# A change to a kernel

A Trainium2 kernel in raw Bass. Each change is traced through the code before it is run; then its result is given, and at the end why.

## The inputs

From the reference program:

~~~python
D_MODEL = 1024
BATCH = 1
SEQ = 512
DEPTH = 2
DEC_BATCH = 8
DEC_SEQ = 1
PAST_LEN = 1024
PAGE_SIZE = 128
N_MIXERS = 2
N_CONV_LAYERS = (DEPTH + 1) // 2
N_ATTN_LAYERS = DEPTH // 2
SC_WIDTH = 3
GROUPS = ((128, 1), (512, 4), (2048, 16))
N_GROUPS = len(GROUPS)
H_SLOT = 8
HEAD_DIM = 64
ATTN_WIDTH = H_SLOT * HEAD_DIM
QKV_WIDTH = N_GROUPS * 3 * ATTN_WIDTH
N_BUCKETS = 32
MAX_DISTANCE = 2048
QB = 128
D_FF = 2816
FFN_CONV_WIDTH = 3
EPS = 1e-6
SCALE = HEAD_DIM ** -0.5
NEG = -1e30
kernel_name = 'hybrid_shortconv_dilated_swa_convffn_step'
_drawn_inputs = setup_inputs
def setup_inputs(seed: int = 0) -> dict:
    key = jax.random.key(seed)
    ks = jax.random.split(key, 24)
    def nrm(k, shape, scale):
        return scale * jax.random.normal(k, shape, jnp.float32)
    buf = [min(win, PAST_LEN) for win, _ in GROUPS]
    return {
        'x_prompt': nrm(ks[0], (BATCH, SEQ, D_MODEL), 1.0),
        'x_sample': nrm(ks[1], (DEC_BATCH, DEC_SEQ, D_MODEL), 1.0),
        'state_sc_conv': nrm(ks[2], (N_CONV_LAYERS, DEC_BATCH, SC_WIDTH - 1, D_MODEL), 1.0),
        'cache_kv_d1': nrm(ks[3], (N_ATTN_LAYERS, DEC_BATCH, buf[0], 2, H_SLOT, HEAD_DIM), 1.0),
        'cache_kv_d4': nrm(ks[4], (N_ATTN_LAYERS, DEC_BATCH, buf[1], 2, H_SLOT, HEAD_DIM), 1.0),
        'cache_kv_d16': nrm(ks[5], (N_ATTN_LAYERS, DEC_BATCH, buf[2], 2, H_SLOT, HEAD_DIM), 1.0),
        'state_ffn_conv': nrm(ks[6], (DEPTH, DEC_BATCH, FFN_CONV_WIDTH - 1, D_FF), 1.0),
        'norm_mix': 1.0 + nrm(ks[7], (DEPTH, D_MODEL), 0.02),
        'norm_ffn': 1.0 + nrm(ks[8], (DEPTH, D_MODEL), 0.02),
        'sc_w_in': nrm(ks[9], (N_CONV_LAYERS, D_MODEL, 3 * D_MODEL), D_MODEL ** -0.5),
        'sc_conv_w': nrm(ks[10], (N_CONV_LAYERS, SC_WIDTH, D_MODEL), SC_WIDTH ** -0.5),
        'sc_w_out': nrm(ks[11], (N_CONV_LAYERS, D_MODEL, D_MODEL), D_MODEL ** -0.5),
        'attn_w_qkv': nrm(ks[12], (N_ATTN_LAYERS, D_MODEL, QKV_WIDTH), D_MODEL ** -0.5),
        'attn_q_norm': 1.0 + nrm(ks[13], (N_ATTN_LAYERS, HEAD_DIM), 0.02),
        'attn_k_norm': 1.0 + nrm(ks[14], (N_ATTN_LAYERS, HEAD_DIM), 0.02),
        'attn_w_out': nrm(ks[15], (N_ATTN_LAYERS, ATTN_WIDTH, D_MODEL), ATTN_WIDTH ** -0.5),
        'rel_bias': nrm(ks[16], (N_BUCKETS, N_GROUPS * H_SLOT), 0.5),
        'ffn_w_gate': nrm(ks[17], (DEPTH, D_MODEL, D_FF), D_MODEL ** -0.5),
        'ffn_w_up': nrm(ks[18], (DEPTH, D_MODEL, D_FF), D_MODEL ** -0.5),
        'ffn_conv_w': nrm(ks[19], (DEPTH, FFN_CONV_WIDTH, D_FF), FFN_CONV_WIDTH ** -0.5),
        'ffn_conv_b': nrm(ks[20], (DEPTH, D_FF), 0.02),
        'ffn_w_down': nrm(ks[21], (DEPTH, D_FF, D_MODEL), D_FF ** -0.5),
    }
def setup_inputs(seed=0):
    import zlib
    import numpy as np
    out = dict(_drawn_inputs(seed))
    spreads = {}
    factors = {'attn_q_norm': 8.0, 'attn_k_norm': 4.128, 'ffn_conv_b': 5.049}
    for name, (base, spread) in spreads.items():
        noise = np.random.default_rng([zlib.crc32(name.encode()), seed]).standard_normal(out[name].shape)
        drawn = base * np.exp(spread * noise) if base else spread * noise
        out[name] = __import__('jax').numpy.asarray(drawn.astype(out[name].dtype))
    for name, factor in factors.items():
        out[name] = (out[name] * factor).astype(out[name].dtype)
    return out
~~~

## The kernel

This version passes the check below. Parts that the changes do not touch are left out, as marked.

~~~python
import math
from contextlib import ExitStack
import numpy as np
import concourse.bass as bass
from concourse import mybir
F32 = mybir.dt.float32
F32R = mybir.dt.float32r
ALU = mybir.AluOpType
ACT = mybir.ActivationFunctionType
AX_X = mybir.AxisListType.X
P = 128
D = 1024
DK = D // P
SEQ = 512
NS = 8
HALF = 260
HP = SEQ // 2
HS = NS // 2
FF = 2816
FK = FF // P
# ... lines 21 to 24 left out
NG = 3
# ... lines 26 to 35 left out
BIG = 3.0e38
EPS = 1e-6
SCALE = DH ** -0.5
NCLS = 4
CW = SEQ + 2 + 3 * NS
CO = CW - 2
QB = P // NCLS
ALL_CUT = HALF // 2
CUT = HP // 2
T0W = 2 * P + NCLS
# ... lines 46 to 52 stand in the diff
NPC = 7 * DK + 8 * FK
def t5_bucket(dist):
    exact = NB // 2
    n = np.asarray(dist, dtype=np.float32)
# ... lines 57 to 78 left out
class Stage:
# ... lines 80 to 84 left out
    def chunk(self, it, c):
        return it * self.per_body + (self.chunk0 + c)
    def tile(self, it, t):
        return it * self.tiles_per_body + (self.tile0 + t)
    def loads(self, it, c):
        s = c % 4
        return it * (16 * self.slot_per_body[s]) + 16 * (self.loads0[s] + c // 4 + 1)
# ... lines 92 to 94 left out
class Gated:
# ... lines 96 to 98 left out
        for it in range(FK // 2):
            self.starts.append(self.starts[-1] + (6 if it in PAIRED else 4))
    def chunk(self, it, c):
        return self.chunk0 + self.starts[it] + c
    def tile(self, it, t):
        return self.tile0 + 4 * it + t
    def loads(self, it, s):
        return 16 * (self.loads0[s] + it + 1)
    def place(self, old):
        it, c = divmod(old, 4)
# ... lines 109 to 111 left out
class Chain:
    def __init__(self, eng, sem):
        self.eng, self.sem, self.base = eng, sem, 0
        self.it, self.per, self.local = 0, 0, 0
    def begin(self, it=0, per=0):
        self.it, self.per, self.local = it, per, 0
    def after(self, ins):
        ins.then_inc(self.sem, 1)
        self.local += 1
        self.eng.wait_ge(self.sem, self.it * self.per + (self.base + self.local))
# ... lines 122 to 124 left out
def build(nc, x_prompt, x_sample, state_sc, cache1, cache4, cache16, state_ffn, norm_mix, norm_ffn, sc_w_in,
# ... lines 126 to 134 left out
    with ExitStack() as ctx:
        def sb(name, shape, dt=F32):
            return ctx.enter_context(nc.sbuf_tensor(name, shape, dt))
        def sem(name):
            return ctx.enter_context(nc.semaphore(name))
        x = sb("x", [P, DK, 2, HALF])
        with ExitStack() as same:
            h_both = same.enter_context(nc.sbuf_tensor("h_both", [P, 2, DK, 2, HALF], F32R))[:]
# ... lines 143 to 145 left out
        ssq = sb("ssq", [P, 2, HALF])
        wraw = sb("wraw", [P, 4, DK, P])
        wh = [sb(f"wh{s}", [P, DK, P], F32R) for s in range(2)]
        wl = [sb(f"wl{s}", [P, DK, P], F32R) for s in range(2)]
# ... lines 150 to 156 left out
        sv = sb("sv", [P, CO])
        sq = sv[:, 0:2 * HALF].rearrange("p (h n) -> p h n", h=2)
        with ExitStack() as same:
            s12 = same.enter_context(nc.sbuf_tensor("s12", [P, DK, P], F32))[:]
        y32 = sb("y32", [P, 2, HALF])
        t1 = sb("t1", [P, 2, HALF])
        params = sb("params", [P, NPC])
# ... lines 164 to 166 left out
        newh_tok = sb("newh_tok", [P, 4 * P])
# ... lines 168 to 176 left out
        with ExitStack() as same:
            same.enter_context(nc.sbuf_tensor("ahead_of_ring", [P, (FK - 4) * 2 * HALF], F32))
            ring = same.enter_context(nc.sbuf_tensor("ring", [P, 2, DK, P], F32R))[:]
        with ExitStack() as same:
            same.enter_context(nc.sbuf_tensor("ahead_of_sums", [P, (FK + 12) * 2 * HALF], F32))
            h_sums = same.enter_context(nc.sbuf_tensor("h_sums", [P, 2, 2, KH, 2, HALF], F32R))[:]
# ... lines 183 to 185 left out
        yf = big[:, 0:FK * 2 * HALF].rearrange("p (f h n) -> p f h n", f=FK, h=2)
        gained_x = yf[:, 10:10 + DK]
        raw_sums = yf[:, 2:2 + DK].rearrange("p (j k) h n -> p j k h n", j=2)
# ... lines 189 to 216 left out
        acc = ctx.enter_context(nc.psum_tensor("acc", [P, 2, 2, 512], F32))
        M = ctx.enter_context(nc.psum_tensor("M", [P, 2, 512], F32))
        N = ctx.enter_context(nc.psum_tensor("N", [P, 2, 512], F32))
        chunk_loaded = [sem(f"chunk_loaded{s}") for s in range(4)]
        hi_done = sem("hi_done")
        split_done = sem("split_done")
        chunk_used = sem("chunk_used")
        acc_free = sem("acc_free")
# ... lines 225 to 245 left out
        low_kept = sem("low_kept")
        set_sum = sem("set_sum")
# ... lines 248 to 261 left out
        y_ready = sem("y_ready")
# ... lines 263 to 331 left out
        sums_ready = sem("sums_ready")
        part_done = sem("part_done")
        snap = sem("snap")
        gx_ready = sem("gx_ready")
        t_sum = sem("t_sum")
        t_hi = sem("t_hi")
        t_lo = sem("t_lo")
        out_done = sem("out_done")
# ... lines 340 to 345 left out
        S_IN, S_OUT, S_GU0, S_DN0, S_QKV, S_WO, S_GU1, S_DN1 = stages
        DN_CUT = ((0, 8), (8, 15), (15, 22))
# ... lines 348 to 658 left out
        def _(pool):
# ... lines 660 to 681 left out
            def used(n):
# ... lines 683 to 704 left out
        GAIN = (PC_MIX, PC_FFN, PC_MIX + DK, PC_FFN + DK)
# ... lines 706 to 713 left out
        def paired(a, b, cut):
            lo, hi = ((0, cut), (cut, HALF))[b]
            return a[:, :, lo:hi].rearrange("p h n -> p n h")
# ... lines 717 to 737 left out
        def cut2(a):
            return a.rearrange("p h (b n) -> p h b n", b=2)
# ... lines 740 to 752 left out
        KEYS = {4: (0, 0), 7: (0, 1), 0: (1, 2)}
        def qkv_bank(cc):
            return M[:] if cc == 7 else acc[:, 1] if cc in (1, 3, 5, 8) else acc[:, 0]
        YOFF = (0, NP_)
# ... lines 757 to 779 stand in the diff
            act.dma_start(xs_in, x_sample.rearrange("b s (k p) -> (b s k) p", p=P)).then_inc(xs_arrived, 16)
            act.dma_start(mix_rows, norm_mix.rearrange("l (k p) -> (l k) p", p=P)).then_inc(mix_rows_in, 16)
            act.dma_start(rows[0:2 * DK, 0, :], norm_ffn.rearrange("l (k p) -> (l k) p", p=P)) \
# ... lines 783 to 785 left out
            def split_hi(st, it, c):
                k = split_tiles(st, it, c)
                act.wait_ge(chunk_loaded[c % 4], st.loads(it, c))
                nc.scalar.activation(wh[c % 2][:, 0:k], wraw[:, c % 4, 0:k], ACT.Copy).then_inc(hi_done, 1)
# ... lines 790 to 799 left out
            def gained(norm, m, n):
# ... lines 801 to 804 left out
                nc.scalar.activation(hh[:, bass.ds(m, 1)], x[:, bass.ds(m, 1)], ACT.Copy,
                                     scale=params[:, bass.ds(m + c, 1)]).then_inc(h_ready, 1)
# ... lines 807 to 810 left out
            def rms(norm, early=None):
                if norm:
                    act.wait_ge(ssq_ready, (norm + 1) * DK + 1)
                    nc.scalar.activation(sq_high, ssq[:], ACT.Copy).then_inc(ssq_hi, 1)
                if early:
                    early()
                act.wait_ge(ms_ready, 2 * norm + 1)
                src, dst = (by_half(N), cut2(r[:])) if norm else (N[:, :, 0:HALF], r[:])
                nc.scalar.activation(dst, src, ACT.Ln, bias=small[:, 7:8]).then_inc(ms_ready, 1)
                act.wait_ge(ms_ready, 2 * norm + 2)
                nc.scalar.activation(r[:], r[:], ACT.Exp, scale=-0.5).then_inc(r_ready, 1)
            def conv_act(v, f, hist, keep, nk, wcol, bcol):
# ... lines 823 to 828 left out
                if bcol is None:
                    nc.scalar.activation(cv[:], u[:, 0:CO], ACT.Copy,
                                         scale=params[:, bass.ds(f + wcol, 1)]).then_inc(c0_ready, 1)
                else:
                    nc.scalar.activation(cv[:], u[:, 0:CO], ACT.Identity, bias=params[:, bass.ds(f + bcol, 1)],
                                         scale=params[:, bass.ds(f + wcol, 1)]).then_inc(c0_ready, 1)
                k = newh[:, 0:18 * nk].rearrange("p (x f) -> p x f", f=nk)[:, :, bass.ds(f, 1)]
                nc.scalar.activation(k[:, 0:16].rearrange("p (b w) o -> p b (w o)", w=2), u_rows[:, :, 1:3], ACT.Copy)
                nc.scalar.activation(k[:, 16:18].rearrange("p w o -> p (w o)"), u[:, SEQ:SEQ + 2],
                                     ACT.Copy).then_inc(rows_kept, 1)
            def y_hi(n, slot):
# ... lines 840 to 853 stand in the diff
                nc.scalar.activation(hh[:, m, :, 0:HP], x_bank(m), ACT.Copy,
                                     scale=params[:, PC_MIX + m:PC_MIX + m + 1]).then_inc(h_ready, 1)
            def x_copy(m):
                act.wait_ge(hl_ready, m + 1)
                nc.scalar.activation(x[:, m, :, 0:HP], x_bank(m), ACT.Copy).then_inc(x_act, 1)
            act.wait_ge(half_loaded, 16)
            nc.scalar.activation(wh[0][:, 0:DK // 2], wraw[:, 0, 0:DK // 2], ACT.Copy).then_inc(hi_first, 1)
# ... lines 861 to 863 left out
            act.wait_ge(chunk_loaded[0], 16)
            nc.scalar.activation(wh[0][:, DK // 2:DK], wraw[:, 0, DK // 2:DK], ACT.Copy).then_inc(hi_done, 1)
# ... lines 866 to 899 left out
            ch.end()
            def ffn(layer, gu, dn, norm, v0, y0, x0, next_norm):
                pc = PC_L[layer]
                def conv(f):
# ... lines 904 to 911 stand in the diff
                    act.wait_ge(conv_done, 2 * it + i + (v0 + 1))
                    keep_low(gu, it, c, bank, u_prompt)
                def keep_up(it, i):
                    act.wait_ge(y_ready, 2 * it + i + y0)
                    keep_low(gu, it, 2 * i + 1, acc[:, 1], y32[:])
                def y_high(f):
                    act.wait_ge(y_ready, f + y0 + 1)
                    nc.scalar.activation(yl_r[:, f], yf[:, f], ACT.Copy).then_inc(yh_ready, 1)
                def first_gates():
                    conv(0)
                    step(gu, 0, 1)
                    silu(0)
                    keep_up(0, 0)
# ... lines 925 to 937 stand in the diff
                    silu(0)
                    step(gu, 0, 3)
# ... lines 940 to 991 stand in the diff
                        step(gu, it, 2 * i)
                        conv(f)
                        for g in SPLIT_N[it][i]:
                            y_high(g)
                        silu(f)
                        keep_up(it, i)
                        step(gu, it, 2 * i + 1)
                ch.begin()
                if layer:
                    nc.scalar.preload_act_table(ACT.Silu)
                    opened_gates()
# ... lines 1003 to 1012 stand in the diff
                if next_norm is not None:
                    step(dn, 0, 0)
                rows_out(layer)
                def down(it, last, done=0):
                    for c in range(12):
                        if c >= done:
                            step(dn, it, c, last)
                        if c % 3 == 2 and next_norm is not None:
                            m = it * 4 + c // 3
                            gained(next_norm, m, m + x0)
# ... lines 1023 to 1030 left out
            def rows_out(layer):
# ... lines 1032 to 1035 left out
                for j in range(4):
                    lo, hi = j * nt, (j + 1) * nt
                    if lo < ns:
                        n = min(hi, ns) - lo
                        act.dma_start(srows[lo:lo + n, :], newh_tok[0:n, j * P:(j + 1) * P]).then_inc(out_done, 16)
                    if hi > ns:
                        a = max(lo, ns)
                        act.dma_start(prows[a - ns:hi - ns, :], newh_tok[a - lo:nt, j * P:(j + 1) * P]) \
                            .then_inc(out_done, 16)
            for c in range(8):
# ... lines 1046 to 1048 left out
                if c == 1:
                    act.wait_ge(rows_tok, 1)
                    act.dma_start(s_sc.rearrange("l b w (k p) -> (l b w k) p", p=P), newh_tok[:, 0:P]) \
                        .then_inc(out_done, 16)
                    act.dma_start(p_sc.rearrange("l b w (k p) -> (l b w k) p", p=P), newh_tok[0:16, P:2 * P]) \
# ... lines 1054 to 1060 stand in the diff
            rms(1, first_gate)
            nc.scalar.preload_act_table(ACT.Silu)
            ffn(0, S_GU0, S_DN0, 1, DK, DK, 2 * DK, 2)
            ch.begin()
            def exp_unit(n, h2):
                act.wait_ge(neg_ready, 2 * n + h2 + 1)
                nc.scalar.activation(lg[h2], lg[h2], ACT.Exp, bias=small[:, 8 * h2 + 1:8 * h2 + 2], scale=-1.0,
                                     accum_out=small[:, 8 * h2 + 2:8 * h2 + 3]).then_inc(e_ready, 1)
            def scale_unit(n):
                act.wait_ge(inv_sum, n + 1)
                nc.scalar.activation(lg[1], lg[1], ACT.Copy, scale=small[:, 11:12]).then_inc(p_ready1, 1)
            def pt_copy(n, bank, h2):
                act.wait_ge(pt_ready, 2 * n + h2 + 1)
                nc.scalar.activation(pt[h2], bank[:, h2, :], ACT.Copy).then_inc(pt_kept, 1)
# ... lines 1075 to 1102 left out
            def pair_y(pair):
                act.wait_ge(o_kept, pair * NCLS + NCLS)
                dst = yh_r[:, pair, :, 0:HP]
# ... lines 1106 to 1178 left out
            def last_high(m):
                act.wait_ge(x_ready, m + (3 * DK + 1))
                nc.scalar.activation(hh[:, m], x[:, m], ACT.Copy,
                                     scale=params[:, GAIN[3] + m:GAIN[3] + m + 1]).then_inc(h_ready, 1)
# ... lines 1183 to 1188 left out
                last_high(m)
                last_square(m - 1)
            last_high(DK - 1)
            last_square(6)
# ... lines 1193 to 1199 stand in the diff
                                 ACT.Copy).then_inc(fin_tok_act, 1)
            act.wait_ge(fin_t, 2)
            nc.scalar.activation(tok_last[:, 0], M[:, 1, 0:P], ACT.Copy).then_inc(fin_tok_act, 1)
            act.wait_ge(fin_tok_act, 2)
            act.dma_start(y_prompt[0, 0:P, (DK - 1) * P:D], tok_last[:, 0]).then_inc(out_done, 16)
        @block.vector
        def _(dve):
            V = nc.vector
            ch = Chain(dve, dve_chain)
            def split_lo(st, it, c):
                dve.wait_ge(hi_done, st.chunk(it, c) + 1)
                k = split_tiles(st, it, c)
                V.tensor_tensor(wl[c % 2][:, 0:k], wraw[:, c % 4, 0:k], wh[c % 2][:, 0:k].bitcast(F32),
                                ALU.subtract).then_inc(split_done, 1)
            def splits(st, it, c, last=False):
                if last and c >= st.per_body - 2:
                    return
                for di, cc in ahead(st, c):
                    split_lo(st, it + di, cc)
# ... lines 1219 to 1228 left out
            def rms(norm, early=None):
                if norm:
                    dve.wait_ge(ssq_hi, norm)
                    V.tensor_tensor(sq_low, ssq[:], sq_high.bitcast(F32), ALU.subtract).then_inc(ssq_lo, 1)
                if early:
                    early()
                dve.wait_ge(ms_ready, 2 * norm + 1)
                if norm < 1:
                    ch.after(V.memset(ssq[:], 0.0))
                dve.wait_ge(r_ready, norm + 1)
            def residual(st, it, c, par, m, n, wide):
                xm = x[:, bass.ds(m, 1)].rearrange("p o h n -> p (o h) n")
                dve.wait_ge(chunk_used, st.chunk(it, c) + 1)
                if wide is None:
                    V.tensor_tensor(cut2(xm), by_half(acc[:, par]), cut2(xm), ALU.add).then_inc(x_ready, 1)
                else:
                    V.tensor_tensor(wide_set(xm), wide_part(acc[:, par], 1), wide_set(xm), ALU.add).then_inc(x_sum, 1)
                    V.tensor_tensor(rest_set(xm), rest_part(acc[:, par]), rest_set(xm), ALU.add)
                    dve.wait_ge(x_sum, m + (wide + 1))
                    V.tensor_tensor(wide_set(xm), wide_part(acc[:, par], 0), wide_set(xm), ALU.add) \
# ... lines 1249 to 1274 stand in the diff
                V.tensor_tensor(rest_set(dst), rest_part(src), rest_set(factor), ALU.mult)
                dve.wait_ge(set_sum, n)
                return V.tensor_tensor(wide_set(dst), wide_set(dst), wide_set(factor), ALU.mult)
            def taps(v, f, w1, w2):
                dve.wait_ge(c0_ready, v + 1)
                ch.after(V.scalar_tensor_tensor(out=cv[:], in0=u[:, 1:1 + CO], scalar=params[:, bass.ds(f + w1, 1)],
                                                in1=cv[:], op0=ALU.mult, op1=ALU.add))
                V.scalar_tensor_tensor(out=cv[:], in0=u[:, 2:2 + CO], scalar=params[:, bass.ds(f + w2, 1)],
                                       in1=cv[:], op0=ALU.mult, op1=ALU.add).then_inc(conv_done, 1)
            def y_lo(n, slot):
                dve.wait_ge(yh_ready, n + 1)
                V.tensor_tensor(yl_r[:, bass.ds(slot, 1)].rearrange("p o h n -> p (o h) n"), y32[:],
                                yh[:, bass.ds(slot, 1)].rearrange("p o h n -> p (o h) n"),
                                ALU.subtract).then_inc(yl_ready, 1)
                dve.wait_ge(yl_ready, n + 1)
            V.memset(small[:, 0:1], 0.0).then_inc(split_done, 4)
# ... lines 1291 to 1338 left out
            def square_sum(norm, n, a, b, squares, sums=0):
# ... lines 1340 to 1343 left out
                last = V.tensor_tensor(square_at(b), square_at(a), square_at(b), ALU.add) if a \
# ... lines 1345 to 1403 left out
            def rows_flush(n):
                dve.wait_ge(rows_t, n + 1)
                if n == 0:
                    V.tensor_copy(newh_tok[:, 0:P], N[:, 1, 0:P])
                    V.tensor_copy(newh_tok[0:16, P:2 * P], N[0:16, 1, P:2 * P]).then_inc(rows_tok, 1)
                else:
                    dve.wait_ge(out_done, 16 * (2 if n == 1 else 7 + 2 * NG))
                    nt = 18 * FK // 4
                    V.tensor_copy(newh_tok[0:nt, :], N[0:nt, 1, :]).then_inc(rows_tok, 1)
            for m in range(DK):
                it, c = m // 4, m % 4
                residual(S_OUT, it, c, c % 2, m, m + DK, None if m < 2 else -2)
                splits(S_OUT, it, c)
                gained(1, m, m + DK)
                if m == 1:
                    rows_flush(0)
                    dve.wait_ge(vec_mm, 1)
                    for j in range(3):
# ... lines 1422 to 1428 stand in the diff
                    last = V.transpose(xt_blocks[:, m, h2 * HP:(h2 + 1) * HP], x[:, m, h2, 0:HP])
                last.then_inc(tok_ready, 1)
                if m == DK - 2:
                    ch.after(V.memset(row_in, 0.0))
                    for h2 in range(2):
                        last = V.tensor_copy(row_in[:, :, h2 * HS:(h2 + 1) * HS], x[:, 0:DK - 1, h2, HP:HALF])
                    ch.after(last)
# ... lines 1436 to 1454 left out
            def ffn(layer, gu, dn, v0, x0, next_norm, rows_n):
                pc = PC_L[layer]
                y0 = v0 + YOFF[layer]
# ... lines 1458 to 1463 left out
                def wide_gate_out(f, src, n):
                    dve.wait_ge(rows_kept, f + (v0 + 1))
                    dve.wait_ge(low_kept, n)
                    V.tensor_tensor(wide_set(u_prompt), wide_part(src, 0), wide_set(u_prompt), ALU.add) \
                        .then_inc(set_sum, 1)
                    V.tensor_tensor(rest_set(u_prompt), rest_part(src)[:, :, 0:CUT], rest_set(prompt(r)), ALU.mult)
                    V.tensor_tensor(u_new, sample_by_half(src), sample(r), ALU.mult)
                    dve.wait_ge(set_sum, n)
                    V.tensor_tensor(wide_set(u_prompt), wide_set(u_prompt), wide_set(r), ALU.mult).then_inc(u_ready, 1)
                    dve.wait_ge(u_ready, f + (v0 + 1))
                    dve.sem_inc(acc_free, 1)
                def silu_kept(f):
                    dve.wait_ge(silu_ready, f + (layer * FK + 1))
                def product_out(f, src):
# ... lines 1478 to 1480 left out
                    dve.sem_inc(y_ready, 1)
                def wide_product_out(f, src, n):
                    dve.wait_ge(low_kept, n)
                    V.tensor_tensor(wide_set(y32), wide_part(src, 0), wide_set(y32), ALU.add).then_inc(set_sum, 1)
# ... lines 1485 to 1488 left out
                    dve.sem_inc(acc_free, 1)
                    dve.sem_inc(y_ready, 1)
                def y_low(f):
                    dve.wait_ge(yh_ready, f + y0 + 1)
                    V.tensor_tensor(yh_r[:, f], yf[:, f], yl_r[:, f].bitcast(F32), ALU.subtract).then_inc(yl_ready, 1)
                def conv(f):
                    taps(f + v0, f, pc + FK, pc + 2 * FK)
                def opened_gates():
                    dve.wait_ge(chunk_used, gu.chunk(0, 0) + 1)
# ... lines 1498 to 1504 stand in the diff
                    gate_out(1, M)
                    splits(gu, 0, 3)
# ... lines 1507 to 1520 stand in the diff
                    wide_gate_out(1, acc[:, 0], n + 3)
                    splits(gu, 0, 2)
                    conv(1)
# ... lines 1524 to 1585 stand in the diff
                        wide_gate_out(f, acc[:, 0], n + 2 * i + 1)
                        splits(gu, it, 2 * i)
                        conv(f)
                        for g in SPLIT_N[it][i]:
                            y_low(g)
                        dve.wait_ge(chunk_used, gu.chunk(it, 2 * i + 1) + 1)
                        wide_product_out(f, acc[:, 1], n + 2 * i + 2)
                        splits(gu, it, 2 * i + 1)
                ch.begin()
                if layer:
                    opened_gates()
# ... lines 1597 to 1606 stand in the diff
                    dve.wait_ge(y_ready, y0 + FK)
                    ch.after(V.memset(ssq[:], 0.0))
                rows_flush(rows_n)
                def scaled_residual(it, c, par, m, n, wide):
                    xm = x[:, m]
                    dve.wait_ge(chunk_used, dn.chunk(it, c) + 1)
                    if wide:
                        V.tensor_tensor(wide_set(t1), wide_part(acc[:, par], 1), wide_set(r), ALU.mult)
                        V.tensor_tensor(rest_set(t1), rest_part(acc[:, par]), rest_set(r), ALU.mult)
                        ch.after(V.tensor_tensor(wide_set(y32), wide_part(acc[:, par], 0), wide_set(r), ALU.mult))
                        dve.sem_inc(acc_free, 1)
                        ch.after(V.tensor_tensor(xm, t1[:], xm, ALU.add))
                        V.tensor_tensor(wide_set(xm), wide_set(y32), wide_set(xm), ALU.add).then_inc(x_ready, 1)
                    else:
                        ch.after(V.tensor_tensor(cut2(t1[:]), by_half(acc[:, par]), cut2(r[:]), ALU.mult))
                        dve.sem_inc(acc_free, 1)
# ... lines 1623 to 1646 left out
            def unit_o(n, bank):
                dve.wait_ge(o_ready, n + 1)
                dst = o32[:].rearrange("p h n -> p (h n)")[:, 0:SEQ].rearrange("p (i c) -> p i c", c=NCLS)
                V.tensor_copy(dst[:, :, n % NCLS], bank[:, OUT]).then_inc(o_kept, 1)
            def unit_max(n, h2):
# ... lines 1652 to 1655 left out
                V.tensor_tensor_reduce(out=lg[h2].rearrange("p (x n) -> p x n", x=2),
                                       in0=M[:, h2, :].rearrange("p (x n) -> p x n", x=2), in1=bias,
                                       scale=-1.0, scalar=BIG, op0=ALU.add, op1=ALU.min,
# ... lines 1659 to 1755 left out
            def sample_max(ps, bank):
                dve.wait_ge(samp_l, ps + 1)
                V.tensor_tensor_reduce(out=sl, in0=bank[0:W, 0:NSC], in1=small[0:W, 0:1].to_broadcast([W, NSC]),
                                       scale=-1.0, scalar=BIG, op0=ALU.add, op1=ALU.min,
# ... lines 1760 to 1769 left out
            def sample_y(ps):
                dve.wait_ge(ys_hi, ps + 1)
                for h2 in range(2):
                    s = slice(h2 * DH, h2 * DH + DH)
                    last = V.tensor_tensor(yl_r[s, ps, :, HP:HALF], sample_rows(s, h2), yh[s, ps, :, HP:HALF],
# ... lines 1775 to 1885 left out
            def last_low(m):
                dve.wait_ge(x_ready, m + (3 * DK + 1))
                dve.wait_ge(h_ready, m + (3 * DK + 1))
                V.scalar_tensor_tensor(out=hl[:, m], in0=x[:, m], scalar=params[:, GAIN[3] + m:GAIN[3] + m + 1],
                                       in1=hh[:, m].bitcast(F32), op0=ALU.mult,
                                       op1=ALU.subtract).then_inc(hl_ready, 1)
            last_residual(0)
            for m in range(DK):
# ... lines 1894 to 1896 left out
                if m == 4:
                    splits(S_WO, 0, 7)
            for n, (a, b) in enumerate(((0, 1), (2, 3), (4, 5))):
                square_sum(3, n, a, b, 2 * n + 2)
            square_sum(3, 3, 0, 3, 0, 2)
            splits(S_GU1, 0, 0)
# ... lines 1903 to 1909 stand in the diff
            V.tensor_copy(tok_last[:, 2], N[:, 0, 0:P]).then_inc(fin_tok, 1)
        @block.tensor
        def _(pe):
            T = nc.tensor
            def transpose(out, in_):
                k = in_.shape[0]
                return T.transpose(out, in_, ident[0:k, 0:k])
            def products(st, it, c, par, nk, xh, xl, k0, first, last, inserts=None, cut=ALL_CUT,
                         dst=None):
                g = st.chunk(it, c)
                dst = acc[:, par] if dst is None else dst
                pe.wait_ge(split_done, g + 5)
# ... lines 1922 to 1931 left out
            def wide_products(st, it, c, par, nk, both, k0, first, last, inserts=None, top=0):
                g = st.chunk(it, c)
                pe.wait_ge(split_done, g + 5)
                h, l = wh[c % 2], wl[c % 2]
                wide, some, rest = wide_bank(acc[:, par]), pair_bank(acc[:, par], 0, CUT), \
                    pair_bank(acc[:, par], 1, CUT)
                for k in range(nk):
                    if inserts and k in inserts:
                        inserts[k]()
                    start, stop = first and k == 0, last and k == nk - 1
                    high, low = both[:, top, k0 + k], both[:, 1 - top, k0 + k]
                    T.matmul(wide, h[:, k, :], wide_pairs(both[:, :, k0 + k]), start=start, stop=False)
                    T.matmul(rest, h[:, k, :], paired(high, 1, CUT), start=start, stop=False)
                    T.matmul(rest, h[:, k, :], paired(low, 1, CUT), start=False, stop=False)
                    T.matmul(some, l[:, k, :], paired(high, 0, CUT), start=False, stop=stop)
                    ins = T.matmul(rest, l[:, k, :], paired(high, 1, CUT), start=False, stop=stop)
                ins.then_inc(chunk_used, 1)
            def free_acc(st, it, t, d=2):
                pe.wait_ge(acc_free, st.tile(it, t) + (3 - d))
# ... lines 1951 to 2086 left out
            for g, j, lo, w in ((0, 0, 0, 512), (0, 1, 512, 512), (1, 2, V0, 256), (2, 2, V0 + 256, 256)):
                ins = T.matmul(M[QB * j:QB * j + H, 0, lo % 512:lo % 512 + w], rb[:, g * H:(g + 1) * H],
                               hotb[:, lo:lo + w], start=True, stop=True)
            ins.then_inc(vec_mm, 1)
            for c in range(2, 4):
                free_acc(S_OUT, 0, c)
                wide_products(S_OUT, 0, c, c % 2, DK, y_both, 0, True, True)
            for c in range(4):
                free_acc(S_OUT, 1, c)
                wide_products(S_OUT, 1, c, c % 2, DK, y_both, 0, True, True)
# ... lines 2097 to 2133 stand in the diff
                        wide_products(gu, 0, c, c % 2, DK, h_both, 0, True, True,
# ... lines 2135 to 2149 stand in the diff
                    ins = transpose(N[0:nt, 1, j * P:(j + 1) * P], newh[:, j * nt:(j + 1) * nt])
                ins.then_inc(rows_t, 1)
                def down(it, c, narrow=False):
                    k0, k1 = DN_CUT[c % 3]
                    if c % 3 == 0:
                        free_acc(dn, it, c // 3)
                    waits = {}
                    if c < 3:
                        waits[0] = lambda n=min(k1, FK - 1): pe.wait_ge(yl_ready, y0 + n)
                    if c == 2:
                        waits[FK - 1 - k0] = lambda: pe.wait_ge(yl_ready, y0 + FK)
                    if narrow:
                        products(dn, it, c, (c // 3) % 2, k1 - k0, yl_r, yh_r, k0, c % 3 == 0, c % 3 == 2, waits,
                                 ALL_CUT if norm is not None else CUT)
                    else:
                        wide_products(dn, it, c, (c // 3) % 2, k1 - k0, y_both, k0, c % 3 == 0, c % 3 == 2, waits, 1)
# ... lines 2166 to 2177 left out
            def unit_logits(n):
# ... lines 2179 to 2187 left out
                for t in range(4):
                    q0, k0 = cls * P + QB * t, max(t - 1, 0) * P
# ... lines 2190 to 2206 left out
            def unit_values(n):
# ... lines 2208 to 2217 left out
                for t in range(4):
                    for h2, s in enumerate(heads):
                        if t == 0:
                            lo, hi, e = 0, 2 * QB, pt[h2][:, P:P + 2 * QB]
                        elif t < 3:
                            lo, hi = QB * t, QB * (t + 2)
                            e = pt[h2][:, lo:lo + 2 * (P + QB)].rearrange("p (x n) -> p x n", x=2)[:, :, 0:QB]
                        else:
                            lo, hi, e = QB * t, P, pt[h2][:, QB * t:P]
# ... lines 2227 to 2457 left out
            k0, k1 = DN_CUT[2]
# ... lines 2459 to 2492 left out
~~~

## The check

Each version is built for the chip and then run in the instruction-level simulator with its race detector on. The run must end, and the outputs must be finite and agree with the reference within bounds. A version can fail by a data race, a semaphore race, a deadlock, NaN or inf, wrong values, a read of memory that it has not written, or a refusal by the build. The simulator fills memory that was never written with NaN and refuses most reads of bytes that still belong to an earlier tile.

## Change 1, to the kernel above

~~~diff
--- before.py
+++ after.py
@@ -46,7 +46,7 @@
 TBW = T0W + 2 * P
 V0 = 1024
 VW = V0 + 512
-PAIRED = tuple(range(1, 9))
+PAIRED = ()
 KH = DK // 2
 PC_MIX, PC_FFN, PC_SCW = 0, 2 * DK, 4 * DK
 PC_L = (7 * DK, 7 * DK + 4 * FK)
@@ -757,23 +757,12 @@
         IN_WIDE = 3 * (DK - 1) - 1
         def body_kept(layer, it):
             if layer:
-                return IN_WIDE + 4 + 2 * len(PAIRED) + 8 + sum(2 if b in PAIRED else 4 for b in range(1, it))
+                return body_kept(0, FK // 2) + sum(2 if b in PAIRED else 4 for b in range(1, it))
             return IN_WIDE + sum(2 if b in PAIRED else 4 for b in range(it))
         def paired_done(layer, it):
             return layer * len(PAIRED) + sum(b in PAIRED for b in range(it))
-        SPLIT_AT = {2: (0,), 3: (1,), 4: (2,), 5: (3,), 6: (4,), 7: (5,), 8: (6,)}
-        SPLIT_N = {9: ((7, 8), (9, 10, 11)), 10: ((12, 13, 14), (15, 16, 17))}
-        def ring_hi(c):
-            return (wh[0], wh[1], ring[:, 0], wh[0], wh[1], ring[:, 0])[c]
-        def ring_lo(c):
-            return (wl[0], wl[1], ring[:, 1], wl[0], wl[1], ring[:, 1])[c]
-        def ring_raw(c):
-            return (wraw[:, 0], wraw[:, 1], wraw[:, 2], s12, wraw[:, 3],
-                    newh_tok[:].rearrange("p (k n) -> p k n", k=KH))[c]
-        def sum_view(a):
-            return a.rearrange("p b (n h) -> p h b n", h=2)
-        C1 = sv[:, 0:2 * HALF].rearrange("p (b m) -> p b m", b=2)
-        C2 = ssq[:]
+        SPLIT_AT = {}
+        SPLIT_N = {it: ((2 * it - 2,), (2 * it - 1,)) for it in range(1, FK // 2)}
         @block.scalar
         def _(act):
             ch = Chain(act, act_chain)
@@ -840,14 +829,6 @@
                 act.wait_ge(y_ready, n + 1)
                 nc.scalar.activation(yh_r[:, bass.ds(slot, 1)].rearrange("p o h n -> p (o h) n"), y32[:],
                                      ACT.Copy).then_inc(yh_ready, 1)
-            def gain_x(norm, ks):
-                for k in ks:
-                    nc.scalar.activation(gained_x[:, k], x[:, k], ACT.Copy,
-                                         scale=params[:, GAIN[norm] + k:GAIN[norm] + k + 1]).then_inc(gx_ready, 1)
-            def sums_high(layer, j, i):
-                act.wait_ge(t_sum, 4 * layer + 2 * j + i + 1)
-                b = slice(i * ALL_CUT, (i + 1) * ALL_CUT)
-                nc.scalar.activation(h_sums[:, 0, j, :, :, b], raw_sums[:, j, :, :, b], ACT.Copy).then_inc(t_hi, 1)
             nc.scalar.preload_act_table_set("natural_log_exp_and_others")
             def x_high(m):
                 act.wait_ge(xt_ready, m + 1)
@@ -904,8 +885,6 @@
                     conv_act(f + v0, f, hist_ffn[:, layer], newh, FK, pc, pc + 3 * FK)
                 def silu(f):
                     act.wait_ge(conv_done, f + (v0 + 2))
-                    if f == 2:
-                        act.wait_ge(t_lo, 4 * layer + 4)
                     nc.scalar.activation(prompt(yf[:, f]), conv_prompt(cv), ACT.Silu)
                     nc.scalar.activation(sample(yf[:, f]), conv_rows(cv), ACT.Silu).then_inc(silu_ready, 1)
                 def keep_gate(it, i, c, bank):
@@ -925,13 +904,9 @@
                     keep_gate(0, 1, 2, acc[:, 0])
                     step(gu, 0, 2)
                     conv(1)
-                    sums_high(layer, 0, 0)
-                    sums_high(layer, 0, 1)
                     silu(1)
                     keep_up(0, 1)
                     step(gu, 0, 3)
-                    sums_high(layer, 1, 0)
-                    sums_high(layer, 1, 1)
                 def opened_gates():
                     conv(0)
                     step(gu, 0, 2)
@@ -940,52 +915,7 @@
                     conv(1)
                     silu(1)
                     act.wait_ge(kv_out, 16 * KV_LOADS * NP_)
-                    for j in range(2):
-                        for i in range(2):
-                            sums_high(layer, j, i)
-                def unit_hi(it, c, used):
-                    act.wait_ge(chunk_used, used + 1)
-                    j = 3 * paired_done(layer, it)
-                    if c in (0, 1, 2):
-                        act.wait_ge(chunk_loaded[c], gu.loads(it, c))
-                    else:
-                        act.wait_ge(sums_ready, j + (1, 3, 2)[c - 3])
-                    hi, raw = ring_hi(c), ring_raw(c)
-                    n = KH if c == 5 else DK
-                    nc.scalar.activation(hi[:, 0:n], raw[:, 0:n], ACT.Copy).then_inc(hi_done, 1)
-                def keep_part(dst, bank):
-                    nc.scalar.activation(dst, bank[:, 0:HALF], ACT.Copy).then_inc(snap, 1)
-                def paired_gates(it):
-                    f, j = 2 * it, 3 * paired_done(layer, it)
-                    if it - 1 in PAIRED:
-                        unit_hi(it, 1, gu.chunk(it - 1, 4))
-                        unit_hi(it, 2, gu.chunk(it - 1, 5))
-                    else:
-                        unit_hi(it, 2, gu.chunk(it - 1, 3))
-                    keep_gate(it, 0, 0, acc[:, 0])
-                    unit_hi(it, 3, gu.chunk(it, 0))
-                    conv(f)
-                    silu(f)
-                    keep_gate(it, 1, 1, acc[:, 1])
-                    unit_hi(it, 4, gu.chunk(it, 1))
-                    act.wait_ge(part_done, j + 1)
-                    act.wait_ge(y_ready, f + y0)
-                    keep_part(C1[:, 0], M[:, 0])
-                    conv(f + 1)
-                    unit_hi(it, 5, gu.chunk(it, 2))
-                    act.wait_ge(part_done, j + 2)
-                    keep_part(C2[:, 1], N[:, 0])
-                    for g in SPLIT_AT.get(it, ()):
-                        y_high(g)
-                    act.wait_ge(chunk_used, gu.chunk(it, 3) + 1)
-                    keep_part(C1[:, 1], M[:, 0])
-                    unit_hi(it + 1, 0, gu.chunk(it, 3))
-                    silu(f + 1)
-                    act.wait_ge(part_done, j + 3)
-                    keep_part(C2[:, 0], N[:, 1])
                 def gates(it):
-                    if it - 1 in PAIRED:
-                        unit_hi(it, 1, gu.chunk(it - 1, 4))
                     for i in range(2):
                         f = it * 2 + i
                         keep_gate(it, i, 2 * i, acc[:, 0])
@@ -1003,10 +933,7 @@
                 else:
                     first_gates()
                 for it in range(1, FK // 2):
-                    if it in PAIRED:
-                        paired_gates(it)
-                    else:
-                        gates(it)
+                    gates(it)
                 for f in range(SPLIT_N[FK // 2 - 1][1][-1] + 1, FK):
                     y_high(f)
                 ch.end()
@@ -1054,7 +981,6 @@
                         .then_inc(out_done, 16)
             def first_gate():
                 act.wait_ge(vec_out, 48)
-                gain_x(1, range(DK))
                 act.wait_ge(conv_done, DK + 1)
                 keep_low(S_GU0, 0, 0, acc[:, 0], u_prompt)
                 step(S_GU0, 0, 0)
@@ -1193,7 +1119,7 @@
             step(S_GU1, 0, 0)
             last_square(7)
             step(S_GU1, 0, 1)
-            rms(3, lambda: gain_x(3, range(DK)))
+            rms(3)
             ffn(1, S_GU1, S_DN1, 3, DK + FK, DK + FK, 4 * DK, None)
             act.wait_ge(fin_t, 1)
             nc.scalar.activation(tok_last[:, 1:4:2], M[:, 0, 0:2 * P].rearrange("p (t n) -> p t n", n=P),
@@ -1249,26 +1175,6 @@
                         .then_inc(x_ready, 1)
                 dve.wait_ge(x_ready, n + 1)
                 dve.sem_inc(acc_free, 1)
-            def part_sums(layer, which):
-                b = (slice(0, ALL_CUT), slice(ALL_CUT, HALF))
-                h1, h2 = gained_x[:, 0:KH], gained_x[:, KH:DK]
-                t12, t34 = raw_sums[:, 0], raw_sums[:, 1]
-                for i in which:
-                    dve.wait_ge(gx_ready, DK * layer + (KH if i == 0 else DK))
-                    dst, a, c = ((t12[:, :, :, b[0]], h1[:, :, :, b[1]], h1[:, :, :, b[0]]),
-                                 (t12[:, :, :, b[1]], h2[:, :, :, b[1]], t12[:, :, :, b[0]]),
-                                 (t34[:, :, :, b[0]], h2[:, :, :, b[1]], h1[:, :, :, b[1]]),
-                                 (t34[:, :, :, b[1]], h2[:, :, :, b[0]], t12[:, :, :, b[1]]))[i]
-                    if i == 3:
-                        dve.wait_ge(t_sum, 4 * layer + 3)
-                    V.tensor_tensor(dst, a, c, ALU.subtract).then_inc(t_sum, 1)
-            def sums_low(layer):
-                for n in range(4):
-                    j, i = n // 2, n % 2
-                    dve.wait_ge(t_hi, 4 * layer + n + 1)
-                    b = slice(i * ALL_CUT, (i + 1) * ALL_CUT)
-                    V.tensor_tensor(h_sums[:, 1, j, :, :, b], raw_sums[:, j, :, :, b],
-                                    h_sums[:, 0, j, :, :, b].bitcast(F32), ALU.subtract).then_inc(t_lo, 1)
             def wide_readout(dst, src, factor, n):
                 dve.wait_ge(low_kept, n)
                 V.tensor_tensor(wide_set(dst), wide_part(src, 0), wide_set(dst), ALU.add).then_inc(set_sum, 1)
@@ -1422,7 +1328,7 @@
                         last = V.tensor_copy(vec_sb_t[j], M[QB * j:QB * j + H, 0, :])
                     last.then_inc(vec_sb, 1)
             ch.begin()
-            rms(1, lambda: (part_sums(0, (0, 2)), splits(S_GU0, 0, 0)))
+            rms(1, lambda: splits(S_GU0, 0, 0))
             ch.end()
             def tile_blocks(m):
                 for h2 in range(2):
@@ -1498,7 +1404,6 @@
                     gate_out(0, acc[:, 0])
                     conv(0)
                     splits(gu, 0, 2)
-                    part_sums(layer, (1, 3))
                     dve.wait_ge(chunk_used, gu.chunk(0, 1) + 1)
                     product_out(0, acc[:, 1])
                     dve.wait_ge(chunk_used, gu.chunk(0, 2) + 1)
@@ -1507,14 +1412,12 @@
                     conv(1)
                     dve.wait_ge(chunk_used, gu.chunk(0, 3) + 1)
                     product_out(1, N)
-                    sums_low(layer)
                 def first_gates():
                     n = body_kept(layer, 0)
                     dve.wait_ge(chunk_used, gu.chunk(0, 0) + 1)
                     wide_gate_out(0, acc[:, 0], n + 1)
                     conv(0)
                     splits(gu, 0, 1)
-                    part_sums(layer, (1, 3))
                     dve.wait_ge(chunk_used, gu.chunk(0, 1) + 1)
                     wide_product_out(0, acc[:, 1], n + 2)
                     dve.wait_ge(chunk_used, gu.chunk(0, 2) + 1)
@@ -1524,62 +1427,8 @@
                     dve.wait_ge(chunk_used, gu.chunk(0, 3) + 1)
                     wide_product_out(1, acc[:, 1], n + 4)
                     splits(gu, 0, 3)
-                    sums_low(layer)
-                def unit_lo(it, c):
-                    dve.wait_ge(hi_done, gu.chunk(it, c) + 1)
-                    n = KH if c == 5 else DK
-                    V.tensor_tensor(ring_lo(c)[:, 0:n], ring_raw(c)[:, 0:n], ring_hi(c)[:, 0:n].bitcast(F32),
-                                    ALU.subtract).then_inc(split_done, 1)
-                def lower_product(it):
-                    f, j = 2 * it + 1, 4 * paired_done(layer, it)
-                    dve.wait_ge(snap, j + 4)
-                    dve.wait_ge(chunk_used, gu.chunk(it, 5) + 1)
-                    ch.after(V.tensor_tensor(C2, C2, M[:, 0:1, 0:HALF].to_broadcast([P, 2, HALF]), ALU.add))
-                    dve.sem_inc(acc_free, 2)
-                    silu_kept(f)
-                    V.tensor_tensor(cut2(yf[:, f]), sum_view(C2), cut2(yf[:, f]), ALU.mult).then_inc(y_ready, 1)
-                def paired_gates(it):
-                    f, n, i = 2 * it, body_kept(layer, it), paired_done(layer, it)
-                    a11, a12 = wraw[:, 2, 0:KH], wraw[:, 2, KH:DK]
-                    a21, a22 = wraw[:, 3, 0:KH], wraw[:, 3, KH:DK]
-                    s1, s2, s3 = s12[:, 0:KH], s12[:, KH:DK], ring_raw(5)
-                    if it - 1 in PAIRED:
-                        unit_lo(it, 1)
-                        lower_product(it - 1)
-                    unit_lo(it, 2)
-                    dve.wait_ge(chunk_loaded[3], gu.loads(it, 3))
-                    ch.after(V.tensor_tensor(s1, a21, a22, ALU.add))
-                    V.tensor_tensor(s2, s1, a11, ALU.subtract).then_inc(sums_ready, 1)
-                    if it == 1:
-                        dve.wait_ge(out_done, 16 * (2 if layer == 0 else 7 + 2 * NG))
-                    V.tensor_tensor(s3, a11, a21, ALU.subtract).then_inc(sums_ready, 1)
-                    dve.wait_ge(chunk_used, gu.chunk(it, 0) + 1)
-                    wide_gate_out(f, acc[:, 0], n + 1)
-                    unit_lo(it, 3)
-                    dve.wait_ge(sums_ready, 3 * i + 2)
-                    V.tensor_tensor(a21, a12, s2, ALU.subtract).then_inc(sums_ready, 1)
-                    conv(f)
-                    dve.wait_ge(chunk_used, gu.chunk(it, 1) + 1)
-                    wide_gate_out(f + 1, acc[:, 1], n + 2)
-                    unit_lo(it, 4)
-                    dve.wait_ge(snap, 4 * i + 1)
-                    dve.wait_ge(chunk_used, gu.chunk(it, 2) + 1)
-                    V.tensor_tensor(C1[:, 0], M[:, 1, 0:HALF], C1[:, 0], ALU.add)
-                    conv(f + 1)
-                    unit_lo(it, 5)
-                    for g in SPLIT_AT.get(it, ()):
-                        y_low(g)
-                    unit_lo(it + 1, 0)
-                    dve.wait_ge(snap, 4 * i + 3)
-                    dve.wait_ge(chunk_used, gu.chunk(it, 4) + 1)
-                    ch.after(V.tensor_tensor(C1[:, 1], N[:, 0, 0:HALF], C1[:, 1], ALU.add))
-                    silu_kept(f)
-                    V.tensor_tensor(cut2(yf[:, f]), sum_view(C1), cut2(yf[:, f]), ALU.mult).then_inc(y_ready, 1)
                 def gates(it):
                     n = body_kept(layer, it)
-                    if it - 1 in PAIRED:
-                        unit_lo(it, 1)
-                        lower_product(it - 1)
                     for i in range(2):
                         f = it * 2 + i
                         dve.wait_ge(chunk_used, gu.chunk(it, 2 * i) + 1)
@@ -1597,10 +1446,7 @@
                 else:
                     first_gates()
                 for it in range(1, FK // 2):
-                    if it in PAIRED:
-                        paired_gates(it)
-                    else:
-                        gates(it)
+                    gates(it)
                 for f in range(SPLIT_N[FK // 2 - 1][1][-1] + 1, FK):
                     y_low(f)
                 if layer == 0:
@@ -1903,7 +1749,7 @@
             square_sum(3, 4, 6, 7, DK)
             square_sum(3, 5, 7, 5, 0, 5)
             square_sum(3, 6, 0, 5, 0, 6)
-            rms(3, lambda: (splits(S_GU1, 0, 1), part_sums(1, (0, 2))))
+            rms(3, lambda: splits(S_GU1, 0, 1))
             ch.end()
             ffn(1, S_GU1, S_DN1, DK + FK, 4 * DK, None, 2)
             dve.wait_ge(fin_t, 3)
@@ -2097,37 +1943,6 @@
             pe.wait_ge(rows_tok, 1)
             pe.wait_ge(vec_sb, 1)
             def ffn(layer, gu, dn, y0, norm):
-                def block_product(bank, c, k0, both, x0, b, onto=False):
-                    h, l = ring_hi(c), ring_lo(c)
-                    for k in range(KH):
-                        for n, (w, i) in enumerate(((h, 0), (h, 1), (l, 0))):
-                            ins = T.matmul(bank[:, 0:HALF].rearrange("p (n h) -> p n h", h=2), w[:, k0 + k, :],
-                                           paired(both[:, i, x0 + k], b, ALL_CUT),
-                                           start=(not onto and k == 0 and n == 0), stop=(k == KH - 1 and n == 2),
-                                           skip_group_check=onto)
-                    return ins
-                def paired_ups(it):
-                    i = paired_done(layer, it)
-                    a, b_, d, e = M[:, 0], M[:, 1], N[:, 0], N[:, 1]
-                    t12, t34 = h_sums[:, :, 0], h_sums[:, :, 1]
-                    def split(c):
-                        pe.wait_ge(split_done, gu.chunk(it, c) + 5)
-                    pe.wait_ge(acc_free, gu.tile(it, 0) + 2)
-                    split(2)
-                    block_product(a, 2, 0, h_both, 0, 0).then_inc(part_done, 1)
-                    block_product(b_, 2, KH, h_both, KH, 0).then_inc(chunk_used, 1)
-                    split(3)
-                    pe.wait_ge(t_lo, 4 * layer + 4)
-                    block_product(d, 3, 0, t12, 0, 0).then_inc(part_done, 1)
-                    pe.wait_ge(snap, 4 * i + 1)
-                    block_product(a, 3, KH, t12, 0, 1, True).then_inc(chunk_used, 1)
-                    split(4)
-                    block_product(e, 4, KH, t34, 0, 1).then_inc(part_done, 1)
-                    pe.wait_ge(snap, 4 * i + 2)
-                    block_product(d, 4, 0, h_both, KH, 1, True).then_inc(chunk_used, 1)
-                    split(5)
-                    pe.wait_ge(snap, 4 * i + 3)
-                    block_product(a, 5, 0, t34, 0, 0, True).then_inc(chunk_used, 1)
                 if norm is not None:
                     for c in range(4):
                         free_acc(gu, 0, c)
@@ -2135,15 +1950,9 @@
                                       first_chunk(norm) if c == 0 else
                                       {1: lambda: mean_square(norm)} if c == 1 else None)
                 for it in range(1, FK // 2):
-                    if it in PAIRED:
-                        for c in range(2):
-                            free_acc(gu, it, c, 4 if layer or it - 1 in PAIRED else 2)
-                            wide_products(gu, it, c, c, DK, h_both, 0, True, True)
-                        paired_ups(it)
-                    else:
-                        for c in range(4):
-                            free_acc(gu, it, c, 4 if c < 2 and it - 1 in PAIRED else 2)
-                            wide_products(gu, it, c, c % 2, DK, h_both, 0, True, True)
+                    for c in range(4):
+                        free_acc(gu, it, c, 4 if c < 2 and layer and it == 1 else 2)
+                        wide_products(gu, it, c, c % 2, DK, h_both, 0, True, True)
                 pe.wait_ge(rows_kept, DK + (layer + 1) * FK + 1)
                 nt = 18 * FK // 4
                 for j in range(4):
~~~

### Trace

1. Hunks in diff order.
- `PAIRED = ()`, which feeds `Gated.starts`, `body_kept` and `paired_done`.
- `body_kept`: layer 1 base rewritten. `SPLIT_AT` emptied, `SPLIT_N` regenerated. `ring_*`, `sum_view`, `C1`, `C2` removed.
- ACT: `gain_x`, `sums_high`, the `t_lo` wait in `silu`, `unit_hi`, `keep_part` and `paired_gates` removed. `gates` loses its paired prologue, the loop always calls `gates`, and `rms(3)` and `first_gate` lose `gain_x`.
- DVE: `part_sums`, `sums_low`, `unit_lo`, `lower_product` and `paired_gates` removed. The two `rms` lambdas keep only `splits`.
- PE: `block_product` and `paired_ups` removed. One loop of four `wide_products`, with `free_acc(..., 4 if c < 2 and layer and it == 1 else 2)`.

2. Chunk numbers. `starts` grows by 4 for every body, so `gu.chunk(it, c)` = chunk0 + 4·it + c. PE waits `split_done >= g + 5`. DVE adds 4 up front (`V.memset(small[:, 0:1], 0.0).then_inc(split_done, 4)`) and one per `split_lo`. A body now makes 4 splits and 4 `chunk_used` increments where a paired one made 6 of each. `loads(it, s)` was already one load per slot per body, so it does not move. The stage offsets, `place` and the DMA loops that read `PAIRED` are left out and not judged.

3. Who splits chunks (1,0) and (1,1)? In the old order `paired_gates(1)` began with `unit_hi(it, 2, gu.chunk(it - 1, 3))`, so chunks 0 and 1 of body 1 had come from the steps after chunks 2 and 3 of body 0. `first_gates` still has `step(gu, 0, 2)` and `step(gu, 0, 3)` on ACT, and `splits(gu, 0, 2)`, `splits(gu, 0, 3)` on DVE. Then `step(gu, 1, 0)` must supply (1,2), exactly as body 9 supplied (9,2) after its prologue split (9,1). Bodies 2 to 10 repeat the old 9 to 10 transition. `opened_gates` has the same two steps. No chunk is left unsplit or split twice.

4. `low_kept` and `set_sum`. Layer 0, body 0: `keep_low` in `first_gate`, `keep_up(0, 0)`, `keep_gate(0, 1, ...)`, `keep_up(0, 1)` make 4. Every later body makes 2 + 2 = 4. `body_kept(0, it)` = IN_WIDE + 4·it: body 1 waits IN_WIDE+5 to +8, body 5 +21 to +24, body 10 +41 to +44. Layer 1: `opened_gates` uses `gate_out` and `product_out`, the non-wide forms, so body 0 adds none. `body_kept(1, 1)` = body_kept(0, 11) = IN_WIDE+44, body 2 gives +48 and body 10 gives +80. The old constant was 4 + 16 + 8 = 28, and old body_kept(0, 11) was 8·2 + 3·4 = 28, so the rewrite is the same rule. `set_sum` is incremented once in each wide readout and waited at the same n, so it follows.

5. `acc_free`. Each body has two `wide_gate_out` and two `wide_product_out`, each ending in `dve.sem_inc(acc_free, 1)`: four, matching `tile0 + 4 * it`. A paired body also gave 2 + `sem_inc(acc_free, 2)`. With d=2 the PE waits for the tile two back, which is the one that used bank `c % 2`. Layer 0, body 1: `first_gates` read acc[0], acc[1], acc[0], acc[1], so d=2 is exact. Layer 1, body 1: body 0 sits in acc[0], acc[1], M, N, so acc[0] was last used by tile 0 and acc[1] by tile 1. For c=0 and c=1 that is four back, hence d=4. For c=2 the user of acc[0] is body 1's c=0, two back, d=2. From body 2 on in layer 1, two back is right again.

6. Could acc be written while still read on ACT? DVE's `wide_gate_out` waits `low_kept >= n`, which ACT's `keep_low` raises, before `acc_free`. The PSUM page of the Trainium skill makes a bank shared by two engines at once an error. Here ACT reads, then DVE, then the PE writes, each behind a semaphore.

7. Coverage of the y tiles. `SPLIT_N` gives body 1 tiles 0 and 1, body 5 tiles 8 and 9, body 10 tiles 18 and 19. The tail starts at `SPLIT_N[10][1][-1] + 1` = 20 and does 20 and 21. All 22, in order, on both engines, so `yh_ready` and `yl_ready` counts match `f + y0 + 1` and the PE's `y0 + n` waits.

8. Can these waits form a cycle? Body 1, i=0: ACT's `y_high(0)` waits `y_ready >= y0 + 1`, product 0, which DVE finished in body 0. DVE's `y_low(0)` comes after `conv(2)`, whose `c0_ready` ACT posts before `y_high(0)`. ACT's `silu(2)` needs `conv_done`, already issued by DVE before `y_low`. `keep_up(1, 0)` needs product 1, older still. At i=1 of body 10, `y_high(19)` needs product 19, from body 9. Nothing waits on something issued behind it.

9. Moved accesses: tiles 0 to 6 are split one body earlier or so than before, writing `yl_r[:, 0]` in body 1 instead of body 2. Earlier readers of that region are the PE's products of the preceding projection. ACT has by then passed `y_ready`, which DVE raised only after `chunk_used` of a gate chunk, and the Tensor engine page of the Trainium skill says matmuls complete in program order, so those products are over. In layer 1 the line `act.wait_ge(kv_out, 16 * KV_LOADS * NP_)` stays in `opened_gates`, ahead of every `y_high`. The exact aliasing lines of `yl_r` and `yh_r` are left out.

10. Waits that left with the removed blocks.
- `t_lo` in `silu(2)` protected `raw_sums`, laid over `yf[:, 2:10]`; nothing writes or reads `raw_sums` now.
- The `out_done` wait at body 1 protected `newh_tok` from `s3`; `rows_flush` still has its own `out_done` wait.
- `gx_ready`, `snap`, `part_done`, `sums_ready`, `t_hi`: neither waiters nor increments remain in the printed lines.
- PE's `t_lo` protected reads of `h_sums`, which are gone.

11. M and N. Without `paired_ups` the next PE write to N is the transpose into `N[0:nt, 1, ...]`, after `rows_kept >= DK + (layer + 1) * FK + 1`. That count needs ACT's conv of f=21, behind `keep_gate`'s `conv_done` wait, which DVE raised long after `product_out(1, N)` in layer 1. In layer 0 the RMS readers of N precede all gates. This is ordered.

12. `ssq` and `sv` served as `C2` and `C1`. `ssq` is cleared after `y_ready >= y0 + FK` in layer 0 as before, and losing a scratch use cannot make it unwritten. `gained_x` and `raw_sums` are only views. In the printed lines no remaining call names a removed helper. `rms(3)` on ACT takes `early=None`, which `if early:` handles.

13. Values. The direct product for each up chunk, `wide_products(..., h_both, ...)`, is the one that bodies 9 and 10 already used, and it drops the subtractions of sums. Accuracy should not fall. The order in which up and gate chunks are loaded differed between paired and plain bodies, and that choice is in unseen DMA lines.

14. Weighing. No fault followed from the printed lines. The riskiest new access is layer 1, body 1, with the PE writing acc[0] and acc[1] after a body that used M and N; `4 if c < 2 and layer and it == 1 else 2` closes it, together with DVE's ordered `acc_free` increments. The remaining doubt lies in the unseen loader and offset lines that depend on `PAIRED`. The forecast is that the version passes.

Verdict before the run: it passes the check (chance of passing: 85 in 100).

### Result

The version passed the check. It also gave the right result on a Trainium2 chip.

## Why change 1 passed

A near version failed with a data race:

~~~text
PsumBankConflict: PSUM bank conflict (core 0): DVE READ(acc) and the earlier Activation READ(acc) both use PSUM bank 0, partitions 0-31, and nothing orders them: the earlier instruction is Activation instruction #726 and engine DVE is only synchronized with Activation instructions through #725.
Prior Instruction I-2605 : ACT Activation wait:S[chunk_used]>=149 out=[dt.float32@u_set+2:[[538, 128], [256, 2], [1, 128]]] in=[dt.float32@acc_set+256:[[2048, 128], [1, 2], [2, 128]], 0, 1, 0] func=ActivationFunctionType.Copy  update:S[low_kept]++1
[cut]
~~~

From that version to this one:

~~~diff
--- before.py
+++ after.py
@@ -758,5 +758,5 @@
         def body_kept(layer, it):
             if layer:
-                return IN_WIDE + 4 + 2 * len(PAIRED) + 8 + sum(2 if b in PAIRED else 4 for b in range(1, it))
+                return body_kept(0, FK // 2) + sum(2 if b in PAIRED else 4 for b in range(1, it))
             return IN_WIDE + sum(2 if b in PAIRED else 4 for b in range(it))
         def paired_done(layer, it):
~~~

The place most easily broken was the `low_kept` base for layer 1. In `wide_gate_out`, `dve.wait_ge(low_kept, n)` makes DVE read an acc bank only after ACT's `keep_low` has read it. `chunk_used` orders both behind the PE, but not behind each other.

Layer 0 leaves IN_WIDE + 44 with `PAIRED = ()`: eleven bodies of 4. Layer 1's body 0 adds none, so body 1's first wait must be IN_WIDE + 45. `return body_kept(0, FK // 2) + ...` gives exactly that.

The near version kept `IN_WIDE + 4 + 2 * len(PAIRED) + 8`, now IN_WIDE + 12, which is 32 short. Body 1 then waited for IN_WIDE + 13, long since reached, and every later wait in the layer stayed 32 behind. Hence the message: DVE READ(acc) against an Activation READ(acc) that updates `low_kept` and writes `u_set`, with DVE synchronized one instruction short. It is likely a layer 1 gate tile; the body is not named.

In the original kernel 4 + 16 + 8 = 28 equalled 8·2 + 3·4 = 28.

The rule is in the message, and the Trainium skill's PSUM page agrees: two engines on one bank and quadrant collide, reads against reads included. The near version on a chip: not run.

The trace in hindsight. The forecast was right. Step 4 decided it, recounting layer 1's base as IN_WIDE+44 against the old 28; step 6 says what the wait protects.

Step 9 is false in "one body earlier or so": by `SPLIT_AT`, tile 0 moves one body, tile 1 from 3 to 1, and tile 6 from 8 to 4.

Step 11 is false in "the RMS readers of N precede all gates": ACT's `rms` calls `early()`, here `first_gate`, before its `Ln` reads N. The `rows_kept` wait still orders the transpose.

Step 5 is false in "Each body has two `wide_gate_out`": layer 1's body 0 uses `gate_out` and `product_out`, as step 4 says. Step 14 is false in "riskiest new access": the old paired body 1 of layer 1 already had the PE write acc[0] and acc[1] there, with the distance 4 from `4 if layer or it - 1 in PAIRED else 2`.

Steps 2, 9 and 13 rested on left-out loader, offset and alias lines, and step 5 on the unseen starting count of `acc_free`; the result settles those doubts for this version.

To carry over. When a change alters how many increments a loop body makes, recompute each later wait base from the new per-body counts, and test any literal constant that had folded in the old ones.
